# A change to a kernel

A Trainium2 kernel in Tile. Each change is traced through the code before it is run; then its result is given, and at the end why.

## The inputs

From the reference program:

~~~python
D_MODEL = 1024
BATCH = 1
SEQ = 256
DEPTH = 4
N_MIXERS = 3
N_A = (DEPTH + 2) // N_MIXERS
N_B = (DEPTH + 1) // N_MIXERS
N_C = DEPTH // N_MIXERS
DA_HEADS = 8
DA_HEAD_DIM = 64
DA_QK = 2 * DA_HEADS * DA_HEAD_DIM
DA_V = DA_HEADS * 2 * DA_HEAD_DIM
HG_EXPAND = 128
HG_HEADS = D_MODEL // HG_EXPAND
HG_KDIM = HG_EXPAND
HG_VDIM = D_MODEL // HG_HEADS
HG_FDIM = HG_HEADS * HG_KDIM
HG_CHUNK = 64
SW_Q_HEADS = 16
SW_KV_HEADS = 2
SW_HEAD_DIM = 64
SW_GROUP = SW_Q_HEADS // SW_KV_HEADS
SW_WINDOW = 128
SW_IN = SW_Q_HEADS * SW_HEAD_DIM + 2 * SW_KV_HEADS * SW_HEAD_DIM
N_BUCKETS = 32
MAX_DISTANCE = 128
N_BIAS_HEADS = 16
BLOCK = 128
D_FF = 4 * D_MODEL
PLE_DIM = 256
ALPHA = (2 * DEPTH) ** 0.25
BETA = (8 * DEPTH) ** -0.25
LN_EPS = 1e-5
RMS_EPS = 1e-6
kernel_name = "hybrid_diffattn_hgrn2_swa_sink_trunk"
_drawn_inputs = setup_inputs
def setup_inputs(seed: int = 0) -> dict:
    key = jax.random.key(seed)
    ks = jax.random.split(key, 24)
    f32 = jnp.float32
    D = D_MODEL
    def nrm(k, shape, scale):
        return jax.random.normal(k, shape, f32) * scale
    return {
        "x": nrm(ks[0], (BATCH, SEQ, D), 1.0),
        "p": nrm(ks[1], (DEPTH, BATCH, SEQ, PLE_DIM), 1.0),
        "rel_bias": nrm(ks[2], (N_BUCKETS, N_BIAS_HEADS), 0.5),
        "hg_lower_bound": nrm(ks[3], (DEPTH, HG_FDIM), 0.1),
        "da_w_in": nrm(ks[4], (N_A, D, 2 * DA_QK + DA_V), D ** -0.5),
        "da_lambda": nrm(ks[5], (N_A, 4, DA_HEAD_DIM), 0.1),
        "da_subln": 1.0 + nrm(ks[6], (N_A, 2 * DA_HEAD_DIM), 0.02),
        "da_w_out": nrm(ks[7], (N_A, DA_V, D), DA_V ** -0.5 * BETA),
        "hg_w_in": nrm(ks[8], (N_B, D, 2 * HG_FDIM + 2 * D), D ** -0.5),
        "hg_gnorm": 1.0 + nrm(ks[9], (N_B, HG_VDIM), 0.02),
        "hg_w_out": nrm(ks[10], (N_B, D, D), D ** -0.5 * BETA),
        "sw_w_in": nrm(ks[11], (N_C, D, SW_IN), D ** -0.5),
        "sw_sinks": nrm(ks[12], (N_C, SW_Q_HEADS), 0.5),
        "sw_w_out": nrm(ks[13], (N_C, SW_Q_HEADS * SW_HEAD_DIM, D), (SW_Q_HEADS * SW_HEAD_DIM) ** -0.5 * BETA),
        "ln_g": 1.0 + nrm(ks[14], (DEPTH, 2, D), 0.02),
        "ln_b": nrm(ks[15], (DEPTH, 2, D), 0.02),
        "w_up": nrm(ks[16], (DEPTH, D, D_FF), D ** -0.5),
        "w_down": nrm(ks[17], (DEPTH, D_FF, D), D_FF ** -0.5 * BETA),
        "w_ple": nrm(ks[18], (DEPTH, PLE_DIM, D), PLE_DIM ** -0.5 * 0.5),
        "w_ple_gate": nrm(ks[19], (DEPTH, D, D), D ** -0.5),
    }
def setup_inputs(seed=0):
    import zlib
    import numpy as np
    out = dict(_drawn_inputs(seed))
    spreads = {}
    factors = {'hg_lower_bound': 8.0, 'da_subln': 8.0, 'hg_gnorm': 21.524, 'sw_sinks': 8.0}
    for name, (base, spread) in spreads.items():
        noise = np.random.default_rng([zlib.crc32(name.encode()), seed]).standard_normal(out[name].shape)
        drawn = base * np.exp(spread * noise) if base else spread * noise
        out[name] = jnp.asarray(drawn.astype(out[name].dtype))
    for name, factor in factors.items():
        out[name] = (out[name] * factor).astype(out[name].dtype)
    return out
~~~

## The kernel

This version passes the check below. Parts that the changes do not touch are left out, as marked.

~~~python
import math
import numpy as np
import concourse.bass as bass
from concourse import mybir
from concourse.masks import make_identity
F32 = mybir.dt.float32
F32R = mybir.dt.float32r
BF16 = mybir.dt.bfloat16
U8 = mybir.dt.uint8
AF = mybir.ActivationFunctionType
ALU = mybir.AluOpType
PSUM = bass.MemoryType.PSUM
DRAM = bass.MemoryType.DRAM
P = 128
D = 1024
S = 256
KT = D // P
DEPTH = 4
ALPHA = (2 * DEPTH) ** 0.25
LN_EPS = 1e-5
RMS_EPS = 1e-6
NEG = -1.0e30
UL = 384
LEVELS = [1, 2, 4, 8, 16, 32, 64]
CH = 2048
HC = 1024
WBUF = 8
RBUF = 3
LS, LV, RV = 3, 2, 1
TAIL = 3
WARM = 10
NA = (2, 2, 3, 2)
def backward(ap):
    dims = [list(d) for d in ap.ap]
    step, n = dims[-1]
    dims[-1] = [-step, n]
    return bass.AP(ap.tensor, ap.offset + (n - 1) * step, dims)
class Weights:
    def __init__(self, tiles):
        self.tiles = tiles
    def sl(self, o, n):
        h, r = o // HC, o % HC
        return [t[h][:, r : r + n] for t in self.tiles]
class Tokens(list):
    def __init__(self, both):
        super().__init__([both[:, :, 0, :], both[:, :, 1, :]])
        self.both = both
class Trunk:
    def __init__(self, tc, ctx, ins, out):
# ... lines 50 to 59 left out
        self.cp = ec(tc.tile_pool(name="cp", bufs=1))
        self.wp = ec(tc.tile_pool(name="wp", bufs=1))
        self.hp = ec(tc.tile_pool(name="hp", bufs=1))
        self.sp = ec(tc.tile_pool(name="sp", bufs=4))
        self.ps = ec(tc.tile_pool(name="ps", bufs=4, space=PSUM))
        self.dr = ec(tc.tile_pool(name="dr", bufs=1, space=DRAM))
    def nm(self, s):
        self.n += 1
        return f"{s}_{self.n}"
    def mm_ps(self):
        return self.ps.tile([P, 512], F32, name=self.nm("mm"), tag="mm")
    def acc_ps(self):
        return self.ps.tile([P, 512], F32, name=self.nm("acc"), tag="acc")
    def push(self, gen):
        self.queue.append(gen)
        return gen
    def fill(self, us):
        while us > 0.05 and self.queue:
            try:
                us -= next(self.queue[0])
            except StopIteration:
                self.queue.pop(0)
    def fill_to(self, gen):
        while any(g is gen for g in self.queue):
            try:
                next(self.queue[0])
            except StopIteration:
                self.queue.pop(0)
    def fill_all(self):
        while self.queue:
            self.fill_to(self.queue[0])
    def split(self, hi, lo, src):
        return (
            self.nc.scalar.activation(hi, src, AF.Copy),
            self.nc.vector.tensor_tensor(lo, src, hi.bitcast(F32), op=ALU.subtract),
        )
    def mark(self, engine, r, lag):
        self.marks[engine].append((self.wpos + lag, r.ins.name))
    def behind(self, r, engine):
        for n, name in reversed(self.marks[engine]):
            if self.wpos > n:
                self.tc.add_manual_dep(
                    r.ins, name,
                    mybir.DependencyInfo(
                        mybir.DependencyClass.NoSync, mybir.DependencyReason.DATA
                    ),
                    reason="order",
                )
                break
    def raw(self, shape):
        return self.wp.tile(shape, F32, name=self.nm("wr"), tag="wr", bufs=RBUF)
    def preload(self, pieces=1):
        self.ahead.append(self.read_w(pieces))
    def load_w(self, pieces=1):
        return self.ahead.pop(0) if self.ahead else self.read_w(pieces)
    def read_w(self, pieces):
        nc = self.nc
# ... lines 117 to 122 left out
        tiles = [[], []]
        for o in range(0, CH, HC):
            for t, tag in zip(tiles, ("wh", "wl")):
                t.append(self.wp.tile([P, HC], F32R, name=self.nm(tag), tag=tag, bufs=WBUF))
            step = min(self.step, CH // pieces)
            for r in range(0, HC, step):
# ... lines 129 to 133 left out
                self.behind(b, "v")
        return Weights(tiles)
    def mm3(self, out, l, r, start, stop):
        mm = self.nc.tensor.matmul
        mm(out, l[0], r[0], start=start, stop=False)
        mm(out, l[0], r[1], start=False, stop=False)
        mm(out, l[1], r[0], start=False, stop=stop)
    def tokmm(self, out, hT, kts, blk, w, offs, start, stop, n=512):
        sl = slice(blk * P, blk * P + P)
        for i, kt in enumerate(kts):
            self.mm3(
                out, [x[:, kt, sl] for x in hT], w.sl(offs[i], n),
                start and i == 0, stop and i == len(kts) - 1,
            )
            yield 0.65 * n / 512
    def colmm(self, bank, hT, w, col, width):
        mm = self.nc.tensor.matmul
        ws = [w.sl(kt * width + col, P) for kt in range(KT)]
        for kt, (wh, _) in enumerate(ws):
            mm(bank, wh, hT.both[:, kt].rearrange("p a t -> p (a t)"), start=kt == 0, stop=False)
            yield 0.23
        for kt, (_, wl) in enumerate(ws):
            mm(bank[:, S:], wl, hT[0][:, kt, :], start=False, stop=kt == KT - 1)
            yield 0.12
    def join(self, out, bank, rev=False):
        x = self.wp.tile([P, S], F32, name=self.nm("cr"), tag="cr", bufs=2)
        self.nc.scalar.copy(x, bank[:, S:])
        views = [y.rearrange("p (b t) -> p b t", b=2) for y in (out, bank[:, :S], x)]
        if rev:
            views[1:] = [backward(y) for y in views[1:]]
        self.nc.vector.tensor_tensor(*views, op=ALU.add)
    def col2(self, hT, done):
        w = self.load_w()
        for c in range(2):
            ps = self.mm_ps()
            yield from self.colmm(ps, hT, w, c * P, 256)
            done(c, ps)
    def half(self, hT, evac, first=False):
        ws, ps = {}, {}
# ... lines 173 to 175 left out
        for blk, c in order:
            if c not in ws:
                ws[c] = self.load_w(4 if first else 1)
            if c == 0:
                ps[blk] = self.mm_ps()
# ... lines 181 to 186 left out
    def part(self, hT, w, c, blk, pieces):
        for ps, (o, n) in pieces:
            yield from self.tokmm(
                ps, hT, (2 * c, 2 * c + 1), blk, w, (o, 1024 + o), c == 0, c == 3, n=n
            )
    def new_hT(self):
        t = self.hp.tile([P, KT, 2, S], F32R, name=self.nm("hT"), tag="hT", bufs=2)
        return Tokens(t)
    def load_x(self, blk, k, pool):
        xr = pool.tile([P, 4, P], F32, name=self.nm("qk"), tag="qk", bufs=3)
        self.nc.sync.dma_start(xr, self.ins["xT"][blk][:, k : k + 4])
        sl = slice(blk * P, blk * P + P)
        self.split(self.hT[0][:, k : k + 4, sl], self.hT[1][:, k : k + 4, sl], xr)
    def setup(self):
        nc, cp = self.nc, self.cp
        self.hT = self.new_hT()
        z = self.wp.tile([P, 512], BF16, name="z", tag="cr", bufs=2)
        nc.vector.memset(z, 0.0)
        pz = self.acc_ps()
        for _ in range(WARM):
            nc.tensor.matmul(pz, z[:, :P], z, start=True, stop=True)
        self.ident = cp.tile([P, P], F32, name="ident")
        make_identity(nc, self.ident)
        self.mhalf = cp.tile([P, 4], F32, name="mhalf")
        nc.gpsimd.memset(self.mhalf, -0.5)
    def bias_rows(self, pool):
        nc, cp, ins = self.nc, self.cp, self.ins
        rb = cp.tile([32, 16], F32, name="rb")
        oh = pool.tile([32, UL], F32, name=self.nm("aT"), tag="aT", bufs=6)
        nc.sync.dma_start(rb, ins["rel_bias"])
        nc.sync.dma_start(oh, ins["onehot"])
        mk = pool.tile([16, 2, UL], F32, name=self.nm("e"), tag="e", bufs=2)
        nc.sync.dma_start(mk, ins["bmask"].rearrange("a i -> (a i)").partition_broadcast(16))
        pu = self.acc_ps()
        nc.tensor.matmul(pu[:16, :UL], rb, oh, start=True, stop=True)
        self.ud = []
        for a in range(2):
            u = pool.tile([16, UL], F32, name=self.nm("aT"), tag="aT", bufs=6)
# ... lines 225 to 227 left out
            d = self.dr.tile([16, UL], F32, name=f"ud{a}")
            nc.sync.dma_start(d, u)
            self.ud.append(d)
    def setup3(self):
        self.h = [self.hp.tile([P, D], F32, name=f"h{b}") for b in range(2)]
        for b in range(2):
            self.nc.sync.dma_start(self.h[b], self.ins["x"][b * P : b * P + P, :])
    def bias_tile(self, pool):
        return pool.tile([P, 16, 256], F32, name=self.nm("bt"), tag="bt", bufs=1)
    def load_bias(self, bt, a, lo, hi):
        d = self.ud[a]
        src = bass.AP(d.tensor, d.offset + lo * UL, [[1, P], [UL, hi - lo], [1, 256]])
        self.nc.sync.dma_start(bt[:, lo:hi], src)
    def load_ln(self, i, j):
        g = self.hp.tile([P, D], F32, name=self.nm("lng"), tag="lng", bufs=1)
        b = self.hp.tile([P, D], F32, name=self.nm("lnb"), tag="lnb", bufs=1)
        self.nc.sync.dma_start(g, self.ins["ln_g"][i, j].partition_broadcast(P))
        self.nc.sync.dma_start(b, self.ins["ln_b"][i, j].partition_broadcast(P))
        return g, b
    def rpow(self, out, var, scale, eps):
        nc = self.nc
        n = var.shape[-1]
        t = self.sp.tile([P, n], F32, name=self.nm("rp"), tag=f"rp{n}")
        nc.vector.tensor_scalar(t, var, scale, eps, op0=ALU.mult, op1=ALU.add)
        nc.gpsimd.tensor_tensor(out, t, self.mhalf[:, :n], op=ALU.pow)
    def to_hT(self, src, blk, hT):
        nc = self.nc
        sl = slice(blk * P, blk * P + P)
        for hf in range(2):
            pt = self.mm_ps()
            for j in range(4):
                c = (hf * 4 + j) * P
                nc.tensor.transpose(pt[:, j * P : j * P + P], src[:, c : c + P], self.ident)
            ks = slice(hf * 4, hf * 4 + 4)
            pv = pt.rearrange("p (k t) -> p k t", k=4)
            self.split(hT[0][:, ks, sl], hT[1][:, ks, sl], pv)
    def layer_norm(self, blk, acc, gb):
        nc = self.nc
        h = self.h[blk]
        st = self.sp.tile([P, 2, 6], F32, name=self.nm("bs"), tag="bs")
# ... lines 268 to 271 left out
        mv = self.sp.tile([P, 2], F32, name=self.nm("mv"), tag="mv")
        nc.vector.bn_aggr(mv, st)
        rs = self.sp.tile([P, 1], F32, name=self.nm("rs"), tag="rs")
        self.rpow(rs, mv[:, 1:2], 1.0, LN_EPS)
        for hf in range(2):
            s = slice(hf * 512, hf * 512 + 512)
            nc.vector.scalar_tensor_tensor(
                h[:, s], h[:, s], mv[:, 0:1], gb[0][:, s], op0=ALU.subtract, op1=ALU.mult
            )
        for hf in range(2):
            s = slice(hf * 512, hf * 512 + 512)
            nc.vector.scalar_tensor_tensor(
                h[:, s], h[:, s], rs, gb[1][:, s], op0=ALU.mult, op1=ALU.add
            )
    def out_begin(self, oT):
        self.wo, self.po, self.oT = [], {}, oT
    def out_part(self, c, blk):
        def gen():
            if c == 0:
                self.po[blk] = [self.mm_ps() for _ in range(2)]
            if blk == 0:
                self.wo.append(self.load_w())
            yield from self.part(
                self.oT, self.wo[c], c, blk, list(zip(self.po[blk], ((0, 512), (512, 512))))
            )
        return self.push(gen())
    def out_end(self, i, later):
        self.fill_all()
        gb = self.load_ln(i, 0)
        hT = self.new_hT()
        self.layer_norm(0, self.po[0], gb)
        for c in later:
            self.out_part(c, 1)
        def norm1():
            self.layer_norm(1, self.po[1], gb)
            yield 0.0
        self.push(norm1())
        if self.pp is None:
            for p in self.ple(i):
                self.push(p)
        self.fill(5.9)
        self.to_hT(self.h[0], 0, hT)
        self.fill_all()
        self.hT = hT
    def ple(self, i):
# ... lines 317 to 319 left out
        def gen(blk):
            if blk == 0:
                pr = self.raw([P, 2, S])
                nc.sync.dma_start(pr, self.ins["pT"][i])
                for t in ("prh", "prl"):
                    ph.append(
                        self.wp.tile([P, 2, S], F32R, name=self.nm(t), tag=t, bufs=1)
# ... lines 327 to 329 left out
            pp = self.hp.tile([P, D], F32, name=self.nm("pp"), tag=f"pp{blk}")
            pps.append(pp)
            for hf in range(2):
                ps = self.mm_ps()
                yield from self.tokmm(
                    ps, ph, (0, 1), blk, w[0], (hf * 512, 1024 + hf * 512), True, True
                )
                nc.scalar.copy(pp[:, hf * 512 : hf * 512 + 512], ps)
        return [gen(0), gen(1)]
    def ffn(self, i, last):
        nc, tc = self.nc, self.tc
        hT = self.hT
        NJ = 16
        with tc.tile_pool(name=f"fp{i}", bufs=4) as fp:
            pad = fp.tile([P, 96], F32, name=self.nm("pad"), tag="pad", bufs=1)
            nc.gpsimd.memset(pad[:, :1], 0.0)
            us = {}
            def new_u(j):
                us[j] = [
                    fp.tile([P, 2, S], F32R, name=self.nm(t), tag=t, bufs=TAIL + 2)
                    for t in ("uh", "ul")
                ]
            def relu2(ps, n):
                r = fp.tile([P, 512], F32, name=self.nm("r"), tag="r", bufs=2)[:, :n]
                x = nc.scalar.activation(r, ps, AF.Relu)
                x = nc.vector.tensor_tensor(r, r, r, op=ALU.mult)
                self.mark("v", x, RV)
                return r
            wa = {}
            def up_tok(js, blk):
# ... lines 360 to 365 left out
                kn = KT // len(js)
                for c, w in enumerate(wa[js]):
                    yield from self.tokmm(
                        ps[:, :n], hT, range(kn * c, kn * c + kn), blk, w,
# ... lines 370 to 372 left out
                def fin():
                    for i, j in enumerate(js):
                        pt = self.mm_ps()
                        for c in range(2):
                            o = (2 * i + c) * P
                            nc.tensor.transpose(
                                pt[:, c * P : c * P + P], r[:, o : o + P], self.ident
                            )
                        sl = slice(blk * P, blk * P + P)
                        pv = pt[:, :256].rearrange("p (k t) -> p k t", k=2)
                        self.split(us[j][0][:, :, sl], us[j][1][:, :, sl], pv)
                fins.append(fin)
            def up(j):
                r = fp.tile([P, 512], F32, name=self.nm("r"), tag="r", bufs=2)
                def done(c, ps):
                    self.join(r[:, c * S : c * S + S], ps)
                yield from self.col2(hT, done)
                nc.vector.scalar_tensor_tensor(r, r, 0.0, r, op0=ALU.max, op1=ALU.mult)
                new_u(j)
                self.split(us[j][0], us[j][1], r.rearrange("p (k t) -> p k t", k=2))
# ... lines 393 to 408 left out
            def down(j, w, blk, hf):
                yield from self.tokmm(
                    acc[blk][hf], us[j], (0, 1), blk, w,
                    (hf * 512, 1024 + hf * 512), j == 0, j == NJ - 1,
                )
# ... lines 414 to 448 left out
            wg = [self.load_w() for _ in range(4)]
            h3 = None if last else self.new_hT()
            for blk in range(2):
                cols = [(0, 512), (512, 512)]
                if last and blk == 1:
                    cols = [(0, 512), (512, 256), (768, 256)]
                ps = [self.mm_ps()[:, :n] for _, n in cols]
                pieces = list(zip(ps, cols))
                for group in (pieces,) if blk == 0 else [[x] for x in pieces]:
                    for c in range(4):
                        self.push(self.part(h2, wg[c], c, blk, group))
                if blk == 0:
                    self.fill(8.13)
                    self.to_hT(self.h[1], 1, h2)
                if blk == 1 and not last:
                    self.fill(4.05)
                    self.to_hT(self.h[0], 0, h3)
                self.fill_all()
                h, pp = self.h[blk], self.pp[blk]
                for acc1, (o, n) in pieces:
                    s = slice(o, o + n)
                    sg = fp.tile([P, 512], F32, name=self.nm("sg"), tag="sg", bufs=2)[:, :n]
                    nc.scalar.activation(sg, acc1, AF.Sigmoid)
                    nc.vector.tensor_tensor(sg, sg, pp[:, s], op=ALU.mult)
                    nc.vector.tensor_tensor(h[:, s], h[:, s], sg, op=ALU.add)
                    if last:
                        nc.sync.dma_start(self.out[blk * P : blk * P + P, s], h[:, s])
            self.hT = h3
            self.pp = None
    def finish_hT(self):
        self.fill(3.25)
        self.to_hT(self.h[1], 1, self.hT)
    def diff_attention(self, i):
        nc, tc, ins = self.nc, self.tc, self.ins
        j = i // 3
        lam_init = 0.8 - 0.6 * math.exp(-0.3 * i)
        spans = (slice(0, P), slice(P, 384))
        bspans = (slice(P, S), slice(0, S))
        with tc.tile_pool(name=f"ap{i}", bufs=2) as ap:
            hT = self.hT
            v = ap.tile([P, 2, D], F32, name=self.nm("v"), tag="v", bufs=1)
            def vhalf(hf, first=False):
                def evac(blk, ps):
                    nc.scalar.copy(v[:, blk, hf * 512 : hf * 512 + 512], ps)
                return self.push(self.half(hT, evac, first))
            v0 = vhalf(0, i == 0)
            if i > 0:
                self.finish_hT()
                bt = self.bias_tile(ap)
                self.load_bias(bt, 0, 0, 16)
            else:
                self.load_x(0, 0, ap)
                self.fill(2.6)
# ... lines 502 to 508 left out
            lamt = ap.tile([P, 4, 64], F32, name=self.nm("lam"), tag="lam", bufs=1)
# ... lines 510 to 512 left out
            sub = ap.tile([P, P], F32, name=self.nm("sub"), tag="sub", bufs=1)
            nc.sync.dma_start(sub, ins["da_subln"][j].partition_broadcast(P))
            ls = ap.tile([P, 2], F32, name=self.nm("ls"), tag="ls", bufs=1)
            lj = ap.tile([P, 64], F32, name=self.nm("lj"), tag="lj", bufs=1)
# ... lines 517 to 521 left out
            nc.scalar.activation(ls, ls, AF.Exp)
            nlam = ap.tile([P, 1], F32, name=self.nm("nlam"), tag="nlam", bufs=1)
            nc.vector.tensor_tensor(nlam, ls[:, 1:2], ls[:, 0:1], op=ALU.subtract)
            nc.vector.tensor_scalar(nlam, nlam, -lam_init, None, op0=ALU.add)
            oT = self.new_hT()
            qks, es, aTs, recs, pos, osb = {}, {}, {}, {}, {}, {}
            def qk_gen(hd):
                def done(c, ps):
                    if c == 0:
                        qks[hd] = ap.tile([P, 2, S], F32, name=self.nm("qk"), tag="qk", bufs=3)
                    self.join(qks[hd][:, c, :], ps, c == 0)
                return self.push(self.col2(hT, done))
            def soft(hd):
                qk = qks.pop(hd)
                e = ap.tile([P, 2, 384], F32, name=self.nm("e"), tag="e", bufs=2)
                mx = self.sp.tile([P, 2, 2], F32, name=self.nm("mx"), tag="mx")
                sm = self.sp.tile([P, 2, 2], F32, name=self.nm("sm"), tag="sm")
                scs = [self.acc_ps() for _ in range(2)]
                rows = [slice(64 * m, 64 * m + 64) for m in range(2)]
                for sc, r in zip(scs, rows):
                    nc.tensor.matmul(
                        sc[:, 0:P], qk[r, 0, 0:P], qk[r, 1, 0:P], start=True, stop=True
                    )
                for sc, r in zip(scs, rows):
                    nc.tensor.matmul(
                        sc[:, P:384], qk[r, 0, P:S], qk[r, 1, :], start=True, stop=True
                    )
                for m, sc in enumerate(scs):
                    for b, s in enumerate(spans):
                        nc.vector.tensor_tensor_reduce(
                            out=e[:, m, s], in0=sc[:, s], in1=bt[:, 2 * hd + m, bspans[b]],
                            op0=ALU.add, op1=ALU.max, scale=1.0, scalar=-3.0e38,
                            accum_out=mx[:, b, m : m + 1],
                        )
                self.mark('v', nc.vector.tensor_scalar(mx, mx, -0.125, None, op0=ALU.mult), LV)
                for m in range(2):
                    for b, s in enumerate(spans):
                        x = nc.scalar.activation(
                            e[:, m, s], e[:, m, s], AF.Exp, bias=mx[:, b, m : m + 1],
                            scale=0.125, accum_out=sm[:, b, m : m + 1],
                        )
                self.mark("s", x, LS)
                rec = self.sp.tile([P, 2, 2], F32, name=self.nm("rec"), tag="rec", bufs=8)
                nc.vector.reciprocal(rec, sm)
                cf = self.sp.tile([P, 2], F32, name=self.nm("cf"), tag="cf")
                nc.vector.scalar_tensor_tensor(
                    cf, rec[:, :, 1], nlam, sm[:, :, 0], op0=ALU.mult, op1=ALU.mult
                )
                for b, s in enumerate(spans):
                    nc.vector.scalar_tensor_tensor(
                        e[:, 0, s], e[:, 1, s], cf[:, b : b + 1], e[:, 0, s],
                        op0=ALU.mult, op1=ALU.add,
                    )
                es[hd], recs[hd] = e, rec
            def attT(hd):
                e = es.pop(hd)
                pt = self.mm_ps()
                for n in range(3):
                    s = slice(n * P, n * P + P)
                    nc.tensor.transpose(pt[:, s], e[:, 0, s], self.ident)
                aT = ap.tile([P, 384], F32, name=self.nm("aT"), tag="aT", bufs=6)
                nc.scalar.copy(aT, pt[:, :384])
                aTs[hd] = aT
            def pv(hd):
                aT, rec = aTs.pop(hd), recs.pop(hd)
                c = slice(hd * P, hd * P + P)
                po = self.acc_ps()
                mm = nc.tensor.matmul
                mm(po[:, 0:P], aT[:, 0:P], v[:, 0, c], start=True, stop=True)
                mm(po[:, P:S], aT[:, P:S], v[:, 0, c], start=True, stop=False)
                mm(po[:, P:S], aT[:, S:384], v[:, 1, c], start=False, stop=True)
                sq = self.sp.tile([P, 2], F32, name=self.nm("sq"), tag="sq")
                o = ap.tile([P, S], F32, name=self.nm("o"), tag="o", bufs=2)
                for b in range(2):
                    s = slice(b * P, b * P + P)
                    nc.scalar.activation(
                        o[:, s], po[:, s], AF.Square, scale=rec[:, b, 0:1],
                        accum_out=sq[:, b : b + 1],
                    )
                rs = self.sp.tile([P, 2], F32, name=self.nm("rs2"), tag="rs2")
                self.rpow(rs, sq, 1.0 / P, RMS_EPS)
                nc.vector.scalar_tensor_tensor(
                    rs, rs, 1.0 - lam_init, rec[:, :, 0], op0=ALU.mult, op1=ALU.mult
                )
                for b in range(2):
                    s = slice(b * P, b * P + P)
                    nc.vector.scalar_tensor_tensor(
                        o[:, s], po[:, s], rs[:, b : b + 1], sub, op0=ALU.mult, op1=ALU.mult
                    )
                osb[hd], pos[hd] = o, po
            def outT(hd):
                o, pt = osb.pop(hd), pos.pop(hd)
                for b in range(2):
                    s = slice(b * P, b * P + P)
                    nc.tensor.transpose(pt[:, S + b * P : S + b * P + P], o[:, s], self.ident)
                self.split(
                    *(x[:, hd, :].rearrange("p (b t) -> p b t", b=2) for x in oT),
                    backward(pt[:, S:].rearrange("p (b t) -> p b t", b=2)),
                )
            gens = [qk_gen(hd) for hd in range(8)]
            v1 = vhalf(1)
            self.fill_to(v0)
            if i == 0:
                bt = self.bias_tile(ap)
                self.load_bias(bt, 0, 0, 2)
            for hd in range(8):
                self.fill_to(gens[hd])
                self.fill(2.93)
                if i == 0 and hd == 0:
                    self.load_bias(bt, 0, 2, 6)
                if i == 0 and hd == 1:
                    self.load_bias(bt, 0, 6, 16)
                if i == 0 and hd == 3:
                    self.setup3()
                soft(hd)
                if hd > 0:
                    attT(hd - 1)
                self.fill(2.6)
                if 0 <= hd - 2 < 4:
                    outT(hd - 2)
                if 0 <= hd - 1 < 4:
                    pv(hd - 1)
            self.fill(0)
            attT(7)
            self.fill_to(v1)
            self.out_begin(oT)
            for c, blk in ((0, 0), (1, 0), (0, 1), (1, 1)):
                self.out_part(c, blk)
            pv(4)
            self.fill(1.3)
            pv(5)
            self.fill(1.3)
            pv(6)
            outT(4)
            self.fill(1.95)
            pv(7)
            outT(5)
            self.fill(1.63)
            outT(6)
            self.fill(1.3)
            outT(7)
            self.fill_all()
            self.out_part(2, 0)
            self.out_part(3, 0)
            self.out_end(i, (2, 3))
    def swa(self, i):
        nc, tc, ins = self.nc, self.tc, self.ins
        spans = (slice(0, P), slice(P, 384))
        bspans = (slice(P, S), slice(0, S))
        with tc.tile_pool(name=f"ap{i}", bufs=2) as ap:
            hT = self.hT
            for p in self.ple(i):
                self.push(p)
            self.finish_hT()
            oT = self.new_hT()
            kv = ap.tile([P, 2, S], F32, name=self.nm("kv"), tag="kv", bufs=1)
            v = ap.tile([P, 2, P], F32, name=self.nm("v"), tag="v", bufs=1)
            def kv_done(c, ps):
                self.join(kv[:, c, :], ps)
            kvg = self.push(self.col2(hT, kv_done))
            bt = self.bias_tile(ap)
            self.load_bias(bt, 1, 0, 16)
            sk = ap.tile([P, 16], F32, name=self.nm("sk"), tag="sk", bufs=1)
            nc.sync.dma_start(sk, ins["sw_sinks"][0].partition_broadcast(P))
            sk8 = ap.tile([P, 16], F32, name=self.nm("sk8"), tag="sk8", bufs=1)
            nc.vector.tensor_scalar(sk8, sk, 8.0, None, op0=ALU.mult)
            qs, es, aTs = {}, {}, {}
            def q_gen(c):
                def done(n, ps):
                    q = ap.tile([P, S], F32, name=self.nm("q"), tag="q", bufs=6)
                    self.join(q, ps, True)
                    qs[2 * c + n] = q
                return self.push(self.col2(hT, done))
            def soft(a):
                q = qs.pop(a)
                e = ap.tile([P, 2, 384], F32, name=self.nm("e"), tag="e", bufs=3)
                mx = self.sp.tile([P, 2, 2], F32, name=self.nm("mx"), tag="mx")
                sm = self.sp.tile([P, 2, 2], F32, name=self.nm("sm"), tag="sm")
                scs = [self.acc_ps() for _ in range(2)]
                rows = [slice(64 * g, 64 * g + 64) for g in range(2)]
                for sc, r in zip(scs, rows):
                    nc.tensor.matmul(sc[:, 0:P], q[r, 0:P], kv[r, 0, 0:P], start=True, stop=True)
                for sc, r in zip(scs, rows):
                    nc.tensor.matmul(sc[:, P:384], q[r, P:S], kv[r, 0, :], start=True, stop=True)
                for g, sc in enumerate(scs):
                    for b in range(2):
                        nc.vector.tensor_tensor_reduce(
                            out=e[:, g, spans[b]], in0=sc[:, spans[b]],
                            in1=bt[:, 8 * g + a, bspans[b]],
                            op0=ALU.add, op1=ALU.max, scale=1.0, scalar=-3.0e38,
                            accum_out=mx[:, b, g : g + 1],
                        )
                skb = [
                    t[:, a::8].unsqueeze(1).to_broadcast([P, 2, 2]) for t in (sk8, sk)
                ]
                nc.vector.tensor_tensor(mx, mx, skb[0], op=ALU.max)
                self.mark('v', nc.vector.tensor_scalar(mx, mx, -0.125, None, op0=ALU.mult), LV)
                se = self.sp.tile([P, 2, 2], F32, name=self.nm("se"), tag="se")
                nc.vector.tensor_tensor(se, mx, skb[1], op=ALU.add)
                for g in range(2):
                    for b, s in enumerate(spans):
                        nc.scalar.activation(
                            e[:, g, s], e[:, g, s], AF.Exp, bias=mx[:, b, g : g + 1],
                            scale=0.125, accum_out=sm[:, b, g : g + 1],
                        )
                self.mark("s", nc.scalar.activation(se, se, AF.Exp), LS)
                nc.vector.tensor_tensor(sm, sm, se, op=ALU.add)
                nc.vector.reciprocal(sm, sm)
                for g in range(2):
                    for b, s in enumerate(spans):
                        nc.vector.tensor_scalar(
                            e[:, g, s], e[:, g, s], sm[:, b, g : g + 1], None, op0=ALU.mult
                        )
                es[a] = e
            def attT(a):
                e = es.pop(a)
                aTs[a] = []
                for g in range(2):
                    pt = self.acc_ps()
                    for n in range(3):
                        s = slice(n * P, n * P + P)
                        nc.tensor.transpose(pt[:, s], e[:, g, s], self.ident)
                    t = ap.tile([P, 384], F32, name=self.nm("aT"), tag=f"aT{g}", bufs=3)
                    nc.scalar.copy(t, pt[:, :384])
                    aTs[a].append(t)
            def pv(a):
                aT = aTs.pop(a)
                po = self.acc_ps()
                mm = nc.tensor.matmul
                for g in range(2):
                    r = slice(64 * g, 64 * g + 64)
                    mm(po[r, 0:P], v[:, 0, r], aT[g][:, 0:P], start=True, stop=True)
                    mm(po[r, P:S], v[:, 0, r], aT[g][:, P:S], start=True, stop=False)
                    mm(po[r, P:S], v[:, 1, r], aT[g][:, S:384], start=False, stop=True)
                self.split(
                    *(x[:, a, :].rearrange("p (b t) -> p b t", b=2) for x in oT),
                    backward(po[:, :S].rearrange("p (b t) -> p b t", b=2)),
                )
            gens = [q_gen(c) for c in range(4)]
            self.fill_to(kvg)
            self.fill(2.6)
            pt = self.acc_ps()
            for b in range(2):
                s = slice(b * P, b * P + P)
                nc.tensor.transpose(pt[:, s], kv[:, 1, s], self.ident)
            nc.scalar.copy(v.rearrange("p a t -> p (a t)"), pt[:, :S])
            for a in range(8):
                if a % 2 == 0:
                    self.fill_to(gens[a // 2])
                self.fill(1.3)
                soft(a)
                self.fill(3.25)
                if a > 1:
                    pv(a - 2)
                self.fill(0.65)
                if a > 0:
                    attT(a - 1)
            self.out_begin(oT)
            for c, blk in ((0, 0), (1, 0), (0, 1)):
                self.out_part(c, blk)
            self.fill(3.9)
            pv(6)
            self.fill(1.3)
            attT(7)
            self.fill(2.6)
            pv(7)
            self.fill_all()
            self.out_part(2, 0)
            self.out_part(3, 0)
            self.out_end(i, (1, 2, 3))
    def hgrn2(self, i):
        nc, tc, ins = self.nc, self.tc, self.ins
        with tc.tile_pool(name=f"ap{i}", bufs=2) as ap:
            hT = self.hT
            v = ap.tile([P, 2, D], F32, name=self.nm("v"), tag="v", bufs=1)
            sg = ap.tile([P, 2, D], F32, name=self.nm("sgt"), tag="sgt", bufs=1)
            def ihalf(hf):
                def evac(blk, ps):
                    nc.scalar.copy(v[:, blk, hf * 512 : hf * 512 + 512], ps)
                return self.push(self.half(hT, evac))
            i0 = ihalf(0)
            self.finish_hT()
            hl = ap.tile([P, DEPTH, KT], F32, name=self.nm("hl"), tag="hl", bufs=1)
            nc.sync.dma_start(hl, ins["hg_lb"])
            hm = ap.tile([P, KT], F32, name=self.nm("hm"), tag="hm", bufs=1)
# ... lines 807 to 816 left out
            lb = ap.tile([P, KT], F32, name=self.nm("lb"), tag="lb", bufs=1)
            ol = ap.tile([P, KT], F32, name=self.nm("ol"), tag="ol", bufs=1)
            for d in range(1, i + 1):
                if d == 1:
                    nc.vector.tensor_tensor(lb, hl[:, d, :], hm, op=ALU.mult)
                else:
                    nc.vector.tensor_tensor(ol, hl[:, d, :], hm, op=ALU.mult)
                    nc.vector.tensor_tensor(lb, lb, ol, op=ALU.add)
            nc.vector.tensor_scalar(ol, lb, -1.0, 1.0, op0=ALU.mult, op1=ALU.add)
            gn = ap.tile([P, P], F32, name=self.nm("gn"), tag="gn", bufs=1)
            nc.sync.dma_start(gn, ins["hg_gnorm"][0].partition_broadcast(P))
            NL = len(LEVELS)
            lmask = ap.tile([P, NL, 256], U8, name=self.nm("lm"), tag="lm", bufs=1)
# ... lines 830 to 834 left out
            )
            oT = self.new_hT()
            def ghalf(hf):
                def evac(blk, ps):
                    t = sg[:, blk, hf * 512 : hf * 512 + 512]
                    nc.scalar.activation(t, ps, AF.Sigmoid)
                    nc.vector.tensor_tensor(t, t, ps, op=ALU.mult)
                    t3 = t.rearrange("p (a d) -> p a d", a=4)
                    nc.vector.tensor_tensor(
                        t3, t3, gn.unsqueeze(1).to_broadcast([P, 4, P]), op=ALU.mult
                    )
                return self.push(self.half(hT, evac))
            qt, Qt, Kt, Ft, At, Xt, ot, pt_ = {}, {}, {}, {}, {}, {}, {}, {}
            def qf_gen(pr):
                qt[pr] = ap.tile([P, 2, S], F32, name=self.nm("hq"), tag="hq")
                Ft[pr] = ap.tile([P, 2, S], F32, name=self.nm("f"), tag="f")
                for a in range(2):
                    hd = 2 * pr + a
                    def done(c, ps):
                        x = ap.tile([P, S], F32, name=self.nm("sig"), tag="sig", bufs=3)
                        self.join(x, ps)
                        if c == 0:
                            y = ap.tile([P, S], F32, name=self.nm("sig"), tag="sig", bufs=3)
                            nc.scalar.activation(y, x, AF.Sigmoid)
                            nc.vector.tensor_tensor(qt[pr][:, a, :], x, y, op=ALU.mult)
                        else:
                            nc.scalar.activation(x, x, AF.Sigmoid)
                            nc.vector.tensor_scalar(
                                Ft[pr][:, a, :], x, ol[:, hd : hd + 1], lb[:, hd : hd + 1],
                                op0=ALU.mult, op1=ALU.add,
                            )
                    yield from self.col2(hT, done)
                Qt[pr] = ap.tile([P, 2, S], F32, name=self.nm("QP"), tag="QP")
                Kt[pr] = ap.tile([P, 2, S], F32, name=self.nm("KS"), tag="KS")
                nc.vector.tensor_scalar(Kt[pr], Ft[pr], -1.0, 1.0, op0=ALU.mult, op1=ALU.add)
                nc.vector.tensor_tensor(Qt[pr], qt[pr], Ft[pr], op=ALU.mult)
            def decay(pr):
                q, QP, KS, f = qt.pop(pr), Qt.pop(pr), Kt.pop(pr), Ft.pop(pr)
                A = ap.tile([P, 4, P], F32, name=self.nm("A"), tag="A", bufs=3)
                pd = self.acc_ps()
                for a in range(2):
                    for b in range(2):
                        s = slice(b * P, b * P + P)
                        n = 2 * a + b
                        nc.tensor.matmul(
                            pd[:, n * P : n * P + P], KS[:, a, s], q[:, a, s], start=True, stop=True
                        )
                nc.vector.tensor_tensor(
# ... lines 883 to 885 left out
                T = f.rearrange("p a t -> p (a t)")
                for lv, h in enumerate(LEVELS):
                    runs = [(0, 32), (64, 96)] if h == 32 else [(0, 64 if h == 64 else P)]
                    pl = self.acc_ps()
                    Qr = QP.rearrange("p a (n two h) -> p a n two h", two=2, h=h)
                    for a in range(2):
                        for b in range(2):
                            n = 2 * a + b
                            g = 64 // h // len(runs)
                            w = 64 // len(runs)
                            for r, (lo, hi) in enumerate(runs):
                                o = n * 64 + r * w
                                n0 = (b * len(runs) + r) * g
# ... lines 899 to 916 left out
                    if h < 64:
                        T2 = ap.tile([P, n2], F32, name=self.nm("T"), tag=f"T{h}")
                        nc.vector.tensor_tensor(T2, Tv[:, :, 0], Tv[:, :, 1], op=ALU.mult)
                        T = T2
# ... lines 921 to 936 left out
                AX = ap.tile([P, 2, P], F32, name=self.nm("AX"), tag="AX", bufs=3)
                nc.scalar.copy(AX.rearrange("p a t -> p (a t)"), px[:, :S])
                At[pr], Xt[pr] = A, AX
            def pv(pr):
                A, AX = At.pop(pr), Xt.pop(pr)
                po = self.acc_ps()
                mm = nc.tensor.matmul
                for a in range(2):
                    c = slice((2 * pr + a) * P, (2 * pr + a) * P + P)
                    o0 = po[:, 2 * a * P : 2 * a * P + P]
                    o1 = po[:, (2 * a + 1) * P : (2 * a + 1) * P + P]
                    mm(o0, A[:, 2 * a, :], v[:, 0, c], start=True, stop=True)
                    mm(o1, AX[:, a, :], v[:, 0, c], start=True, stop=False)
                    mm(o1, A[:, 2 * a + 1, :], v[:, 1, c], start=False, stop=True)
                o = ap.tile([P, 4, P], F32, name=self.nm("o"), tag="o")
                sq = self.sp.tile([P, 4], F32, name=self.nm("sq4"), tag="sq4")
                for n in range(4):
                    nc.scalar.activation(
                        o[:, n, :], po[:, n * P : n * P + P], AF.Square, accum_out=sq[:, n : n + 1]
                    )
                rs = self.sp.tile([P, 4], F32, name=self.nm("rs4"), tag="rs4")
                self.rpow(rs, sq, 1.0 / P, RMS_EPS)
                ot[pr] = (o, po, rs)
            def norm(pr):
                o, po, rs = ot[pr]
                for a in range(2):
                    c = slice((2 * pr + a) * P, (2 * pr + a) * P + P)
                    for b in range(2):
                        n = 2 * a + b
                        nc.vector.scalar_tensor_tensor(
                            o[:, n, :], po[:, n * P : n * P + P], rs[:, n : n + 1], sg[:, b, c],
                            op0=ALU.mult, op1=ALU.mult,
                        )
            def outT(pr):
                o, _, _ = ot.pop(pr)
                pt = self.acc_ps()
                for n in range(4):
                    nc.tensor.transpose(pt[:, n * P : n * P + P], o[:, n, :], self.ident)
                ks = slice(2 * pr, 2 * pr + 2)
                self.split(oT[0][:, ks, :], oT[1][:, ks, :], pt.rearrange("p (k t) -> p k t", k=2))
# ... lines 977 to 1011 left out
    def run(self, depth=DEPTH):
        self.setup()
        for i in range(depth):
            self.step = 512
            (self.diff_attention, self.hgrn2, self.swa)[i % 3](i)
            self.step = HC
            self.ffn(i, i == depth - 1)
def build(tc, ins, out, depth=DEPTH):
    from contextlib import ExitStack
    with ExitStack() as ctx:
        Trunk(tc, ctx, ins, out).run(depth)
def _cols(w, cols):
    return w[:, cols].reshape(KT, P, len(cols)).transpose(1, 0, 2).reshape(P, -1)
def _half(w):
    t = w.reshape(2, 4, P, 512).transpose(0, 2, 1, 3).reshape(2, P, CH)
    return [t[0], t[1]]
def _rows(w):
    t = w.reshape(-1, 2, P, D).transpose(0, 2, 1, 3).reshape(-1, P, CH)
    return [x for x in t]
def _ffn_chunks(up, down, gate, na):
    def upc(j):
        return _cols(up, np.arange(256 * j, 256 * j + 256))
# ... lines 1034 to 1059 left out
            def qf(hd):
                return _cols(w, np.concatenate([hd * 128 + r128, 1024 + hd * 128 + r128]))
# ... lines 1062 to 1112 left out
def kernel(**inputs):
# ... lines 1114 to 1119 left out
    for name, arr in packed.items():
        arrays[f"in_{name}_dram"] = arr
        aps[name] = nc.dram_tensor(
            f"in_{name}_dram", arr.shape, mybir.dt.from_np(arr.dtype), kind="ExternalInput"
        ).ap()
    out = nc.dram_tensor("out_0_dram", (1, S, D), F32, kind="ExternalOutput").ap()
# ... lines 1126 to 1130 left out
~~~

## The check

Each version is built for the chip and then run in the instruction-level simulator with its race detector on. The run must end, and the outputs must be finite and agree with the reference within bounds. A version can fail by a data race, a semaphore race, a deadlock, NaN or inf, wrong values, a read of memory that it has not written, or a refusal by the build. The simulator fills memory that was never written with NaN and refuses most reads of bytes that still belong to an earlier tile. Tile gives a tile its slot at its first write; tiles of one tag take their slots in the order in which the code first writes them, while other ready work may be reordered; a deadlock over slots is found when the kernel is built. The race detector takes semaphore waits and drains, with what follows from them, as order. Queue order serves between TensorE's matmuls and transposes, except in the row-tile case below; on another engine it does not order a compute instruction's write after an earlier compute instruction's read, whatever the distance. It also counts as data races, when nothing orders them, two engines on one PSUM bank and 32-partition quadrant, reads included; two matmuls from different row tiles of one tiling mode into one bank and quadrant; and two Pool instructions in which different Q7 cores both read or both write the same 16 partitions, the cores being counted from each operand's start partition. A wait on an engine's compute instruction covers its earlier compute instructions. Most reads of SBUF or PSUM bytes last written under another tensor's name are refused, padding included.

## Change 1, to the kernel above

~~~diff
--- before.py
+++ after.py
@@ -193,7 +193,7 @@
         t = self.hp.tile([P, KT, 2, S], F32R, name=self.nm("hT"), tag="hT", bufs=2)
         return Tokens(t)
     def load_x(self, blk, k, pool):
-        xr = pool.tile([P, 4, P], F32, name=self.nm("qk"), tag="qk", bufs=3)
+        xr = pool.tile([P, 4, P], F32, name=self.nm("qk"), tag="qk", bufs=4)
         self.nc.sync.dma_start(xr, self.ins["xT"][blk][:, k : k + 4])
         sl = slice(blk * P, blk * P + P)
         self.split(self.hT[0][:, k : k + 4, sl], self.hT[1][:, k : k + 4, sl], xr)
@@ -283,6 +283,22 @@
             nc.vector.scalar_tensor_tensor(
                 h[:, s], h[:, s], rs, gb[1][:, s], op0=ALU.mult, op1=ALU.add
             )
+    def scores(self, qs, ks):
+        x, y, z = [self.acc_ps() for _ in range(3)]
+        sc = [
+            [(x[:, (2 * i + m) * P : (2 * i + m) * P + P], (z, y)[m][:, i * S : i * S + S])
+             for m in range(2)]
+            for i in range(2)
+        ]
+        for i, m, b in (
+            (0, 0, 0), (0, 1, 1), (1, 0, 0), (0, 0, 1), (1, 1, 1), (1, 0, 1), (0, 1, 0), (1, 1, 0)
+        ):
+            r = slice(64 * m, 64 * m + 64)
+            self.nc.tensor.matmul(
+                sc[i][m][b], qs[i][r, b * P : b * P + P], ks[i][r, 0 : b * P + P],
+                start=True, stop=True,
+            )
+        return sc
     def out_begin(self, oT):
         self.wo, self.po, self.oT = [], {}, oT
     def out_part(self, c, blk):
@@ -528,28 +544,22 @@
             def qk_gen(hd):
                 def done(c, ps):
                     if c == 0:
-                        qks[hd] = ap.tile([P, 2, S], F32, name=self.nm("qk"), tag="qk", bufs=3)
+                        qks[hd] = ap.tile([P, 2, S], F32, name=self.nm("qk"), tag="qk", bufs=4)
                     self.join(qks[hd][:, c, :], ps, c == 0)
                 return self.push(self.col2(hT, done))
-            def soft(hd):
-                qk = qks.pop(hd)
+            def soft2(hd):
+                qk = [qks.pop(hd), qks.pop(hd + 1)]
+                sc = self.scores([x[:, 0] for x in qk], [x[:, 1] for x in qk])
+                for i in range(2):
+                    soft(hd + i, sc[i])
+            def soft(hd, sc):
                 e = ap.tile([P, 2, 384], F32, name=self.nm("e"), tag="e", bufs=2)
                 mx = self.sp.tile([P, 2, 2], F32, name=self.nm("mx"), tag="mx")
                 sm = self.sp.tile([P, 2, 2], F32, name=self.nm("sm"), tag="sm")
-                scs = [self.acc_ps() for _ in range(2)]
-                rows = [slice(64 * m, 64 * m + 64) for m in range(2)]
-                for sc, r in zip(scs, rows):
-                    nc.tensor.matmul(
-                        sc[:, 0:P], qk[r, 0, 0:P], qk[r, 1, 0:P], start=True, stop=True
-                    )
-                for sc, r in zip(scs, rows):
-                    nc.tensor.matmul(
-                        sc[:, P:384], qk[r, 0, P:S], qk[r, 1, :], start=True, stop=True
-                    )
-                for m, sc in enumerate(scs):
-                    for b, s in enumerate(spans):
+                for b, s in enumerate(spans):
+                    for m in range(2):
                         nc.vector.tensor_tensor_reduce(
-                            out=e[:, m, s], in0=sc[:, s], in1=bt[:, 2 * hd + m, bspans[b]],
+                            out=e[:, m, s], in0=sc[m][b], in1=bt[:, 2 * hd + m, bspans[b]],
                             op0=ALU.add, op1=ALU.max, scale=1.0, scalar=-3.0e38,
                             accum_out=mx[:, b, m : m + 1],
                         )
@@ -623,27 +633,30 @@
             self.fill_to(v0)
             if i == 0:
                 bt = self.bias_tile(ap)
-                self.load_bias(bt, 0, 0, 2)
-            for hd in range(8):
-                self.fill_to(gens[hd])
+                self.load_bias(bt, 0, 0, 4)
+            for hd in range(0, 8, 2):
+                self.fill_to(gens[hd + 1])
                 self.fill(2.93)
                 if i == 0 and hd == 0:
-                    self.load_bias(bt, 0, 2, 6)
-                if i == 0 and hd == 1:
-                    self.load_bias(bt, 0, 6, 16)
-                if i == 0 and hd == 3:
+                    self.load_bias(bt, 0, 4, 8)
+                if i == 0 and hd == 2:
+                    self.load_bias(bt, 0, 8, 16)
                     self.setup3()
-                soft(hd)
-                if hd > 0:
-                    attT(hd - 1)
+                last = (hd - 2, hd - 1) if hd > 0 else ()
+                for n in last:
+                    attT(n)
+                soft2(hd)
                 self.fill(2.6)
-                if 0 <= hd - 2 < 4:
-                    outT(hd - 2)
-                if 0 <= hd - 1 < 4:
+                if 0 < hd <= 4:
+                    pv(hd - 2)
+                    self.fill(1.3)
                     pv(hd - 1)
-            self.fill(0)
-            attT(7)
+                    self.fill(2.6)
+                    for n in last:
+                        outT(n)
             self.fill_to(v1)
+            for n in (6, 7):
+                attT(n)
             self.out_begin(oT)
             for c, blk in ((0, 0), (1, 0), (0, 1), (1, 1)):
                 self.out_part(c, blk)
@@ -692,21 +705,18 @@
                     self.join(q, ps, True)
                     qs[2 * c + n] = q
                 return self.push(self.col2(hT, done))
-            def soft(a):
-                q = qs.pop(a)
-                e = ap.tile([P, 2, 384], F32, name=self.nm("e"), tag="e", bufs=3)
+            def soft2(a):
+                sc = self.scores([qs.pop(a), qs.pop(a + 1)], [kv[:, 0]] * 2)
+                for i in range(2):
+                    soft(a + i, sc[i])
+            def soft(a, sc):
+                e = ap.tile([P, 2, 384], F32, name=self.nm("e"), tag="e", bufs=4)
                 mx = self.sp.tile([P, 2, 2], F32, name=self.nm("mx"), tag="mx")
                 sm = self.sp.tile([P, 2, 2], F32, name=self.nm("sm"), tag="sm")
-                scs = [self.acc_ps() for _ in range(2)]
-                rows = [slice(64 * g, 64 * g + 64) for g in range(2)]
-                for sc, r in zip(scs, rows):
-                    nc.tensor.matmul(sc[:, 0:P], q[r, 0:P], kv[r, 0, 0:P], start=True, stop=True)
-                for sc, r in zip(scs, rows):
-                    nc.tensor.matmul(sc[:, P:384], q[r, P:S], kv[r, 0, :], start=True, stop=True)
-                for g, sc in enumerate(scs):
-                    for b in range(2):
+                for b in range(2):
+                    for g in range(2):
                         nc.vector.tensor_tensor_reduce(
-                            out=e[:, g, spans[b]], in0=sc[:, spans[b]],
+                            out=e[:, g, spans[b]], in0=sc[g][b],
                             in1=bt[:, 8 * g + a, bspans[b]],
                             op0=ALU.add, op1=ALU.max, scale=1.0, scalar=-3.0e38,
                             accum_out=mx[:, b, g : g + 1],
@@ -765,28 +775,33 @@
                 s = slice(b * P, b * P + P)
                 nc.tensor.transpose(pt[:, s], kv[:, 1, s], self.ident)
             nc.scalar.copy(v.rearrange("p a t -> p (a t)"), pt[:, :S])
-            for a in range(8):
-                if a % 2 == 0:
-                    self.fill_to(gens[a // 2])
+            def pv2(a):
+                pv(a)
+                pv(a + 1)
+            def attT2(a):
+                attT(a)
+                attT(a + 1)
+            for a in range(0, 8, 2):
+                self.fill_to(gens[a // 2])
                 self.fill(1.3)
-                soft(a)
+                if a > 2:
+                    pv2(a - 4)
+                if a == 6:
+                    self.out_begin(oT)
+                    for c, blk in ((0, 0), (1, 0), (0, 1)):
+                        self.out_part(c, blk)
+                soft2(a)
                 self.fill(3.25)
-                if a > 1:
-                    pv(a - 2)
-                self.fill(0.65)
                 if a > 0:
-                    attT(a - 1)
-            self.out_begin(oT)
-            for c, blk in ((0, 0), (1, 0), (0, 1)):
-                self.out_part(c, blk)
-            self.fill(3.9)
-            pv(6)
+                    attT2(a - 2)
             self.fill(1.3)
-            attT(7)
+            pv2(4)
+            self.fill(1.95)
+            attT2(6)
+            self.out_part(2, 0)
             self.fill(2.6)
-            pv(7)
+            pv2(6)
             self.fill_all()
-            self.out_part(2, 0)
             self.out_part(3, 0)
             self.out_end(i, (1, 2, 3))
     def hgrn2(self, i):
~~~

### Trace

1. The hunks, in order.
- `load_x`: tag "qk" goes from bufs 3 to 4.
- New `scores`: three "acc" PSUM tiles `x, y, z` and eight matmuls with K = 64, operands on partitions 0-63 (m=0) or 64-127 (m=1).
- `qk_gen`: "qk" bufs 4. `soft2` pops two heads. `soft` takes `sc` and its reduce loop becomes b-outer.
- Differential main loop: step 2 over heads, new `load_bias` ranges, `attT`/`pv`/`outT` in pairs, `attT(6)`, `attT(7)` after `fill_to(v1)`.
- `swa` `soft`: "e" bufs 3 to 4, `soft2` with `[kv[:, 0]] * 2`.
- `swa` main loop: step 2, `pv2`, `attT2`, `out_begin` at a == 6, `out_part(2, 0)` moved earlier.

2. Layout of `scores`. Each tile is `[P, 512]` fp32, one 2 KiB bank.
- `sc[i][m][0]` is `x[:, (2i+m)*128 : +128]`: columns 0, 128, 256, 384.
- `sc[i][0][1]` is `z[:, i*256 : +256]`.
- `sc[i][1][1]` is `y[:, i*256 : +256]`.
- b=0: lhsT `qs[i][r, 0:128]`, rhs `ks[i][r, 0:128]`, output 128 wide. b=1: lhsT `[r, 128:256]`, rhs `[r, 0:256]`, output 256 wide.

These match the removed matmuls and the widths of `spans` (128, 256). Every group is a single matmul with `start=True, stop=True` on its own columns. The Trainium skill, "PSUM — Partial Sum Buffer", says `first_mm` clears bits and not data, so neighbouring columns survive. The values are right if the writes are ordered.

3. Row tile and bank of each matmul, in issue order (A = partitions 0-63, B = 64-127).
- 1 `(0,0,0)`: A, bank x
- 2 `(0,1,1)`: B, bank y
- 3 `(1,0,0)`: A, bank x
- 4 `(0,0,1)`: A, bank z
- 5 `(1,1,1)`: B, bank y
- 6 `(1,0,1)`: A, bank z
- 7 `(0,1,0)`: B, bank x, columns 128-255
- 8 `(1,1,0)`: B, bank x, columns 384-511

Bank y sees only B and bank z only A. Bank x sees A (1, 3) and B (7, 8). The lhsT free size is 128, so every output covers all 128 partitions and all four quadrants. All eight share one tiling mode (64 rows, 128 columns). The removed code gave each row range its own tile through `zip(scs, rows)`.

4. Does anything order 7 after 1 and 3? The Trainium skill, "TensorE: Matmul & The Clock Gate", says matmuls start and end in program order, but matmuls of different row groups run concurrently. The PSUM page adds that different row tiles must not reach one bank at once and that software has to synchronise them. The check accepts queue order between TensorE instructions except across row tiles, so the three matmuls 4, 5, 6 in between do not count as order. Only a wait or drain can.

5. Could a wait carried by matmuls 4 to 7 imply that 3 has completed? It would have to be on matmul 3 or a later one, or on an instruction of another engine that itself waited for 3 or later.
- Operand waits: `qs`, `ks` come from `join`, traced before `scores` and dependent on `colmm` matmuls, not on 3.
- Slot waits: y is first written at 2, z at 4. The wait at 4 is for the release of an earlier "acc" tile, whose readers belong to work that does not read x.
- Readers of x: the `tensor_tensor_reduce` calls in `soft`, traced after all eight matmuls. Same-bank pairs of two engines are serialised in trace order, so these follow 8; 7 does not wait for them.
- No `self.fill` stands inside `scores`, and Tile adds no wait between matmuls of two row tiles that write one tile.

First trip, layer 0, `soft2(0)`: before it come `fill_to(gens[1])` and `fill(2.93)`. At most `pz` and `pu` are earlier "acc" tiles in the printed lines, with 4 slots. The scheduler might place a projection matmul with a wait between 3 and 7, but that wait would have to descend from 3 or a later matmul to count, which is unlikely within four matmuls. The pair (3, 7) is unordered in bank x, in all four quadrants. `scores` runs 4 times in each of layers 0, 2 and 3, 12 times in all, with the same pattern.

6. "acc" slots (bufs 4), differential loop. hd=0: x, y, z take 3 and are released by the reduces. hd=2: `attT(0)`, `attT(1)` use "mm"; three new tiles; `pv(0)`, `pv(1)` take two `po`, which wait for x, y, z to be freed by Vector reduces that need nothing later. `outT(0)`, `outT(1)` free them in the same trip. hd=4 repeats this with `pv(2)`, `pv(3)`. hd=6 has no `pv`. The tail is unchanged: `pv(4)`, `pv(5)`, `pv(6)` hold 3, `outT(4)` frees one before `pv(7)`. No cycle.

7. SBUF tags, differential loop.
- "e" bufs 2: `attT(hd-2)`, `attT(hd-1)` are traced before `soft2(hd)`, so both slots are free in time.
- "aT" bufs 6: after hd=6 tiles 4 and 5 are live, then 6 and 7; 4 live at most.
- "o" bufs 2: in the loop two are live and freed by `outT`. The tail's `pv(6)` precedes `outT(4)` in trace order; its `o` waits on `outT(4)`'s transposes, which do not depend on that `o`, and these lines are untouched.
- "rec" bufs 8 holds 8 heads. "mx", "sm" have 4 slots, 2 per trip.
- "qk" bufs 4: two popped, and `fill(2.93)` plus `fill(2.6)` cover about one `col2` of 2 × 8 × 0.35 = 5.6, so at most about two are ahead.
- Growth is 2 KiB per partition for "qk". The total cannot be formed, since `__init__` and `read_w` are partly left out.

8. Bias rows at i == 0. `soft(hd)` reads `bt[:, 2*hd+m]`. hd=0,1 need rows 0-3, loaded by `load_bias(bt, 0, 0, 4)`. hd=2,3 need rows 4-7, loaded at hd == 0. Rows 8-15 are loaded at hd == 2, ahead of hd=4. `setup3` runs once, at hd == 2, long before `layer_norm`. All reads have writers.

9. `v` reads. `pv(0..3)` read columns 0-511, written by `v0`, finished by `fill_to(v0)`. `pv(4..7)` follow `fill_to(v1)`.

10. `swa` loop. `gens[a // 2]` yields `qs[a]`, `qs[a+1]`.
- "e" bufs 4: at a=2, tiles 0-3 are live until `attT2(0)`; exactly 4.
- "aT0"/"aT1" bufs 3: `attT2(0)` holds 2; `pv2(0)` at a=4 frees them before `attT2(2)`.
- At a=6, `pv2(2)` completes `oT` tiles 0-3 before `out_part` for c = 0, 1 reads kt 0-3.
- `out_part(2, 0)` reads kt 4, 5 and is pushed after `pv2(4)`; `out_part(3, 0)` follows `pv2(6)`.
- "mm": `fill_to(gens[3])` has ended the projections; `po[0]`, `po[1]` take 4 slots, and `attT` here uses "acc".
- Growth is 3 KiB for "e".

The order is sound; `scores` brings the pair of step 5 here too.

11. Weighing. The row-tile conflict in bank x follows from the printed tuple order and likely does not depend on the schedule; it is first met in `soft2(0)` of layer 0. A space refusal is possible but small growth makes it less likely, and no slot cycle was found. The forecast is a data race: matmuls from row tiles 0-63 and 64-127 into one PSUM bank and quadrant without a wait.

Verdict before the run: it fails with a data race (chance of passing: 6 in 100).

### Result

The version failed with a data race.

~~~text
PsumBankConflict: PSUM bank conflict (core 0): PE WRITE(acc_61_378) and the earlier PE WRITE(acc_61_378) both use PSUM bank 1, partitions 0-31, and nothing orders them: the earlier instruction is PE instruction #153 and engine PE is only synchronized with PE instructions through #133. PSUM collision: two Tensor Engine matmuls from different row tiles (stationary operands at SBUF partitions 0 and 64, tiling mode 64x128) write the same PSUM bank quadrant (partitions 0-127 and 0-127) without ordering. The PE array runs different row tiles of one tiling mode concurrently; on trn2 this is NRT error 1004 (PSUM_COLLISION) at 4 or more fp32 columns per matmul and silently wrong sums at 1-2 columns.
Prior Instruction I-383 :  PE Matmult wait:S[DVE_49]>=35 out=[dt.float32@acc_61_378_set+256:[[512, 128], [1, 128]]] in=[dt.float32@qk_48_316_set+256:[[512, 64], [1, 128]], dt.float32@qk_48_316_set:[[512, 64], [1, 128]]] start_tensor_calc=True stop_tensor_calc=True tile_size=(64, 128) tile_position=(0, 0) 
Current Instruction I-387 :  PE Matmult out=[dt.float32@acc_61_378_set+128:[[512, 128], [1, 128]]] in=[dt.float32@qk_38_261_set+33024:[[512, 64], [1, 128]], dt.float32@qk_38_261_set+32768:[[512, 64], [1, 128]]] start_tensor_calc=True stop_tensor_calc=True tile_size=(64, 128) tile_position=(64, 0) 
~~~

## Trying a fix

Step 5 found it: I-383, PE instruction #153, is matmul 3 (`acc_61_378` column 256, row tile 0); I-387 is matmul 7 (column 128, row tile 64). PE is synchronized only through #133. A repair can separate the row tiles by bank; 768 columns per `m` then need two banks each.

~~~diff
--- before.py
+++ after.py
@@ -285,7 +285,7 @@
             )
     def scores(self, qs, ks):
-        x, y, z = [self.acc_ps() for _ in range(3)]
+        x, w, y, z = [self.acc_ps() for _ in range(4)]
         sc = [
-            [(x[:, (2 * i + m) * P : (2 * i + m) * P + P], (z, y)[m][:, i * S : i * S + S])
+            [((x, w)[m][:, i * P : i * P + P], (z, y)[m][:, i * S : i * S + S])
              for m in range(2)]
             for i in range(2)
~~~

Banks `x` and `z` now see only row tile 0, `w` and `y` only row tile 64, in both attention layers. The tag's 4 slots are unchanged, so space does not grow, but one `scores` call takes all four. They are freed by reduces whose `e` slots depend only on earlier-traced `attT` calls, so no cycle shows. The main risk is a second fault, hidden behind the first, in the regrouped loops. Chance of passing: 87 in 100.

The patched version passed the check.

The run confirms the patched version, which was not run on a chip. It is a cure: `x` and `w` part the row tiles, and the issue order stays. It gives up the spare "acc" slot: the next "acc" tile waits until one of the four is released. "depend only on earlier-traced `attT` calls" does not hold for the first `soft2` of a layer: no `attT` precedes it, and in layer 0 `mk` (`tag="e"`) likely held one of the slots before it, though the call of `bias_rows` is not printed. The "both attention layers" are two kinds of layer, in layers 0, 2 and 3.

## Why change 1 failed

The rule comes from the Trainium skill, "PSUM — Partial Sum Buffer": different row tiles must not reach one bank at once, and software has to synchronise them. The original kernel was protected by `zip(scs, rows)`, one tile per row range.

A chip is harmed when such writes overlap: the skill page gives error 1004 at 4 or more fp32 columns, and these write 128.

The trace in hindsight. Steps 3 and 5 decided it and hold. Step 7's "qk" sum leaves out the `fill(1.3)` and the second `fill(2.6)` of the trips at hd=2 and hd=4; with them, at most two tiles are still ahead. Step 6 lets both `po` tiles of a trip wait for `x`, `y` and `z`; these took three of the four slots, so the first `po` did not have to.

Step 7 could not total SBUF, with `__init__` and `read_w` partly unprinted. The failure came in the simulator, after the build, so for that version step 11's doubt about a space refusal is settled and its finding of no slot cycle holds: neither occurred. The patched version differs only in `scores`, and its pass supports steps 8 to 10. It takes four "acc" tiles, so step 6's count of three does not carry over, though its finding of no cycle does. No second fault showed.

To carry over. When a change packs the outputs of matmuls with fewer than 128 contraction rows into a shared PSUM bank, list each matmul's operand start partition against its bank. Different row tiles of one tiling mode must not write one bank and quadrant without a wait or an explicit drain between them; spacing them out in issue order does not count as order.
